# A change to a kernel

A Trainium2 kernel in raw Bass. Each change is traced through the code before it is run; then its result is given, and at the end why.

## The inputs

From the reference program:

~~~python
D_MODEL = 1024
BATCH = 1
SEQ = 512
DEPTH = 1
DEC_BATCH = 8
DEC_SEQ = 1
PAST_LEN = 1024
PAGE_SIZE = 128
LRU_WIDTH = D_MODEL // 2
LRU_BLOCKS = 8
LRU_BLOCK = LRU_WIDTH // LRU_BLOCKS
CONV_WIDTH = 4
LRU_C = 8.0
N_HEADS = 8
N_KV_HEADS = 2
HEAD_DIM = 64
Q_PER_KV = N_HEADS // N_KV_HEADS
ATTN_WIDTH = N_HEADS * HEAD_DIM
KV_WIDTH = N_KV_HEADS * HEAD_DIM
WINDOW = 128
BLOCK = 128
MIX_WIDTH = LRU_WIDTH + ATTN_WIDTH
IN_WIDTH = 2 * LRU_WIDTH + ATTN_WIDTH + 2 * KV_WIDTH
SPLITS = (LRU_WIDTH, 2 * LRU_WIDTH, 2 * LRU_WIDTH + ATTN_WIDTH, 2 * LRU_WIDTH + ATTN_WIDTH + KV_WIDTH)
N_GROUPS = 4
EXPERTS_PER_GROUP = 8
N_EXPERTS = N_GROUPS * EXPERTS_PER_GROUP
TOP_K = 2
D_EXPERT = D_MODEL // 4
DEEPNORM_ALPHA = (2.0 * DEPTH) ** 0.25
DEEPNORM_BETA = (8.0 * DEPTH) ** -0.25
LN_EPS = 1e-5
RMS_EPS = 1e-6
kernel_name = 'hymba_rglru_swa_sink_hier_moe_deepnorm_step'
~~~

The reference program's inputs, by name, type and shape:

~~~text
x_prompt: float32 [1, 512, 1024]
x_sample: float32 [8, 1, 1024]
c_prompt: float32 [1, 1024]
c_sample: float32 [8, 1024]
state_conv: float32 [1, 8, 3, 512]
state_h: float32 [1, 8, 512]
cache_k: float32 [1, 8, 128, 2, 64]
cache_v: float32 [1, 8, 128, 2, 64]
w_ada: float32 [1, 1024, 6144]
b_ada: float32 [1, 6144]
w_in: float32 [1, 1024, 1792]
conv_w: float32 [1, 4, 512]
conv_b: float32 [1, 512]
w_rg_a: float32 [1, 8, 64, 64]
b_rg_a: float32 [1, 8, 64]
w_rg_x: float32 [1, 8, 64, 64]
b_rg_x: float32 [1, 8, 64]
lru_lambda: float32 [1, 512]
sinks: float32 [1, 8]
g_lru: float32 [1, 512]
g_attn: float32 [1, 512]
w_out: float32 [1, 1024, 1024]
ln1_g: float32 [1, 1024]
ln1_b: float32 [1, 1024]
w_group: float32 [1, 1024, 4]
b_group: float32 [1, 4]
w_router: float32 [1, 4, 1024, 8]
b_router: float32 [1, 4, 8]
w_gate: float32 [1, 32, 1024, 256]
w_up: float32 [1, 32, 1024, 256]
w_down: float32 [1, 32, 256, 1024]
ln2_g: float32 [1, 1024]
ln2_b: float32 [1, 1024]
~~~

## The kernel

This version passes the check below. Parts that the changes do not touch are left out, as marked.

~~~python
import concourse.bass as bass
from concourse import mybir
from contextlib import ExitStack
F32 = mybir.dt.float32
BF16 = mybir.dt.bfloat16
I32 = mybir.dt.int32
U32 = mybir.dt.uint32
ALU = mybir.AluOpType
ACT = mybir.ActivationFunctionType
AX = mybir.AxisListType
P = 128
D = 1024
KD = D // P
T = 512
NS = 8
NT = T + NS
TT = T // P
HALF = 256
NC = NS + 1
W = 512
FW = W // P
# ... lines 22 to 24 left out
NH, NKV, HD = 8, 2, 64
G = NH // NKV
WIN = 128
NG, EPG, NE = 4, 8, 32
DE = 256
NA, NB = EPG, (NE - EPG) // 2
# ... lines 31 to 41 stand in the diff
SCALE = HD ** -0.5
# ... lines 43 to 48 left out
def build(nc, A, O):
    ctx = ExitStack()
    with ctx:
        base = (nc.sbuf_base + 63) // 64 * 64
# ... lines 53 to 60 left out
        def row(name, shape, region, off, dt=F32):
            return place(name, shape, at[region] + off, dt)
        def small(name, shape, dt=F32):
            n = 1
            for s in shape[1:]:
                n *= s
            n *= 2 if dt == BF16 else 4
            t = place(name, shape, small_at[0], dt)
            small_at[0] += (n + 31) // 32 * 32
            assert small_at[0] <= nc.sbuf_usable_end, small_at
            return t
        late_at = [27648]
        def late(name, shape, dt=F32):
            n = 4
            for d in shape[1:]:
                n *= d
            t = row(name, shape, "w", late_at[0], dt)
            late_at[0] += (n + 31) // 32 * 32
            assert late_at[0] <= size["w"]
            return t
        x_tok = row("x_tok", [P, TT + 1, D], "x", 0)
        hT = row("hT", [P, KD, NT], "h", 0)
        yT = row("yT", [P, 2 * FW, NT], "y", 0)
# ... lines 84 to 90 left out
        wrg = row("wrg", [P, 2, FW, P], "w", 21792)
# ... lines 92 to 103 stand in the diff
        ps = row("ps", [P, 2, WIN + 1], "m", 12320)
# ... lines 105 to 108 left out
        knv = row("knv", [NS, 2, P], "m", 16512)
# ... lines 110 to 116 stand in the diff
            row(f"ada_m{j}", [P, 2048], "m", 8192 * j)[:, :] for j in range(2)]
# ... lines 118 to 128 left out
        qT = row("qT", [P, FW, NT], "r", 71744)
# ... lines 130 to 139 left out
        LGT = row("LGT", [NG + NE, NT], "r", 90112)
        rs = row("rs", [P, 264], "r", 96448)
# ... lines 142 to 148 stand in the diff
        yout = row("yout", [P, 2, D], "w", 0)
        ident = small("ident", [P, P])
# ... lines 151 to 153 left out
        ones = small("ones", [P, 32])
        iota_e = small("iota_e", [P, NE])
        iota_i = small("iota_i", [P, NE], I32)
# ... lines 157 to 162 stand in the diff
        tail_in = small("tail_in", [P, FW, 20])
        sinks8 = small("sinks8", [P, 2, NH])
# ... lines 165 to 171 left out
        rT = small("rT", [P, TT + 1, 2])
        brt = small("brt", [NG + NE, 1])
# ... lines 174 to 179 stand in the diff
        rank = small("rank", [P, TT + 1, 2])
        slot = small("slot", [P, TT + 1, 2], U32)
        umax = late("umax", [P, NU])
        unum_i = late("unum_i", [P, 2, NU], I32)
        unum = late("unum", [P, NU])
        uend = late("uend", [P, NU])
# ... lines 186 to 194 stand in the diff
        cand = row("cand", [P, TT + 1, NE], "y", 13152)
# ... lines 196 to 200 left out
        rank_i = late("rank_i", [P, 2, TT + 1, 2], I32)
        shift_i = late("shift_i", [P, TT + 1, 2], I32)
# ... lines 203 to 218 stand in the diff
        h_dram = nc.dram_tensor("h_dram", (NT, D), F32).ap()
        x1_dram = nc.dram_tensor("x1_dram", (NT, D), F32).ap()
        y_dram = nc.dram_tensor("y_dram", (2 * NT, D), F32).ap()
        table = nc.dram_tensor("table", (P * NSTEP, 2), I32).ap()
        def sem(name):
            return ctx.enter_context(nc.semaphore(name))
        c_in, x_in, small_in, kv_in, brow_in, wrg_in = (sem(n) for n in ("c_in", "x_in", "small_in", "kv_in", "brow_in", "wrg_in"))
        ada_in = [sem(f"ada_in{i}") for i in range(4)]
# ... lines 227 to 235 stand in the diff
        small_ps, small_ready = sem("small_ps"), sem("small_ready")
        ada_used, m_ready, m_stored = sem("ada_used"), sem("m_ready"), sem("m_stored")
        mT_ps, mT_ready = sem("mT_ps"), sem("mT_ready")
        h_v, h_a = sem("h_v"), sem("h_a")
        win_ps, zin_ready = sem("win_ps"), sem("zin_ready")
        xc_ready, gate_ps, gate_tanh, decay_ready = sem("xc_ready"), sem("gate_ps"), sem("gate_tanh"), sem("decay_ready")
        bnorm_ready, broot_ready, lru_done, gelu_ready = sem("bnorm_ready"), sem("broot_ready"), sem("lru_done"), sem("gelu_ready")
# ... lines 243 to 246 left out
        snb_ready, sexp_done, sP_ready, sPT_ps, sPT_ready, sO_ps, sO_stored = (sem(n) for n in (
# ... lines 248 to 250 left out
        PT_ps, PT_ready, O_ps, O_stored = (sem(n) for n in ("PT_ps", "PT_ready", "O_ps", "O_stored"))
        sq_ready, ss_sum_ps, ms_ready, rs_ready, rT_ready = (sem(n) for n in (
            "sq_ready", "ss_sum_ps", "ms_ready", "rs_ready", "rT_ready"))
        yg_ready, L_ps, A_ps, L_ready, A_used = (sem(n) for n in (
            "yg_ready", "L_ps", "A_ps", "L_ready", "A_used"))
        var_ready, std_ready, norm_ready, xhat_ready, x1_ready, h2_ready = (sem(n) for n in (
            "var_ready", "std_ready", "norm_ready", "xhat_ready", "x1_ready", "h2_ready"))
        h2_stored, x1_stored = [sem("h2_stored0"), sem("h2_stored1")], sem("x1_stored")
        h2T_ps, h2T_v, h2T_a, lgT_ps, lgT_ready, lg_ps = (sem(n) for n in (
            "h2T_ps", "h2T_v", "h2T_a", "lgT_ps", "lgT_ready", "lg_ps"))
        top_ready, top_exp, hot_ready, rank_ps, rows_ready, slot_ready = (sem(n) for n in (
            "top_ready", "top_exp", "hot_ready", "rank_ps", "rows_ready", "slot_ready"))
# ... lines 263 to 272 stand in the diff
        dve_step, act_step, pool_step = sem("dve_step"), sem("act_step"), sem("pool_step")
# ... lines 274 to 278 left out
        TILES = [(t, P) for t in range(TT)] + [(TT, NS)]
# ... lines 280 to 289 left out
        def _(sp):
# ... lines 291 to 299 left out
            for n, c in enumerate(WCH):
# ... lines 301 to 303 left out
                if n == 3:
# ... lines 305 to 311 left out
                    sp.dma_start(O[6][0, :, 0:CW - 2, :], A["state_conv"][0, :, 1:CW - 1, :]).then_inc(cache_done, 16)
            def load_expert(e, to, got, got_down, parts=(True, True)):
                g, u_, d = (w[e].rearrange("p k f -> p (k f)") for w in (wg_d, wu_d, wd_d))
                if parts[0]:
                    sp.dma_start(to[:, 0:KD * DE], g).then_inc(got, 16)
                    sp.dma_start(to[:, KD * DE:GU], u_).then_inc(got, 16)
# ... lines 318 to 326 stand in the diff
                for g in range(4):
# ... lines 328 to 356 left out
            for i, t, n in MIX:
# ... lines 358 to 360 left out
                sp.dma_start(x1_dram[t * P:t * P + n, :], x_tok[0:n, t, :]).then_inc(x1_stored, 16)
# ... lines 362 to 364 left out
            sp.wait_ge(lg_ps, 1)
# ... lines 366 to 378 stand in the diff
                    parts = (half == 0, half == 1)
                    if kind == "A":
# ... lines 381 to 402 left out
        def _(pool):
            steps = [0]
            def link(ins):
                steps[0] += 1
                ins.then_inc(pool_step, 1)
                pool.wait_ge(pool_step, steps[0])
            def step(ins):
                steps[0] += 1
                ins.then_inc(pool_step, 1)
# ... lines 412 to 484 left out
            for rows_, n, got in ((mod, P, None), (smod, NS, smod_in)):
# ... lines 486 to 489 left out
                pool.tensor_tensor(rows_[0:n, 1, :], rows_[0:n, 1, :], mod[0:n, 3, :], ALU.mult).then_inc(rows_ready, 1)
# ... lines 491 to 500 stand in the diff
            for t, n in TILES:
                for c in range(2):
                    pool.indirect_dma_start(table[:, :], bass.IndirectOffsetOnAxis(ap=slot[0:n, t, c:c + 1], axis=0),
                                            pair_id[0:n, t, c, :], None, bounds_check=P * NSTEP - 1,
                                            oob_is_err=False).then_inc(tab_done, 16)
# ... lines 506 to 508 left out
            pool.dma_start(idx_all[:, :, :], table.rearrange("(p s) w -> p s w", s=NSTEP)).then_inc(idx_in, 16)
            pool.wait_ge(idx_in, 16)
            def counted(*values):
# ... lines 512 to 563 stand in the diff
            def link(ins):
                steps[0] += 1
                ins.then_inc(act_step, 1)
                act.wait_ge(act_step, steps[0])
            act.wait_ge(c_in, 32)
            act.activation(csil[:, :], crow[:, :], ACT.Silu).then_inc(csil_ready, 1)
# ... lines 570 to 659 left out
            def exps(b):
# ... lines 661 to 663 left out
                for h in range(NH):
                    act.activation(Pm[b % 3][:, h, keys], Pm[b % 3][:, h, keys], ACT.Exp, scale=SCALE,
                                   bias=nb[:, b % 2, h:h + 1], accum_out=sums[:, b % 2, h:h + 1]).then_inc(exp_done, 1)
            def pt_count(b):
                return 0 if b == 0 else 2 + 4 * (b - 1)
            def evacuate_PT(b):
                first = pt_count(b)
                kbs = (0, 1) if b else (1,)
                for n, (kb, kv) in enumerate((kb, kv) for kv in range(NKV) for kb in kbs):
                    act.wait_ge(PT_ps, first + n + 1)
# ... lines 674 to 688 stand in the diff
                act.wait_ge(L_ps, i + 1)
                if i >= 2:
                    act.wait_ge(h2_ready, i - 1)
                for c in range(2):
                    src = B[c][:, :] if t < TT else B[7][32 * c:32 * c + n, :]
                    act.activation(u[0:n, i % 2, c * 512:(c + 1) * 512], src, ACT.Copy, scale=rT[0:n, t, 0:1]).then_inc(L_ready, 1)
# ... lines 695 to 712 left out
            act.activation(gt[:, 1, :, :], gt[:, 0, :, :], ACT.Exp).then_inc(top_exp, 1)
# ... lines 714 to 752 stand in the diff
            def link(ins):
                steps[0] += 1
                ins.then_inc(dve_step, 1)
                dve.wait_ge(dve_step, steps[0])
            def step(ins):
                steps[0] += 1
                ins.then_inc(dve_step, 1)
            def settle():
                dve.wait_ge(dve_step, steps[0])
# ... lines 762 to 921 left out
            def store_O(b):
# ... lines 923 to 930 stand in the diff
                            step(i)
            for b in range(TT + 2):
# ... lines 933 to 938 left out
# ... lines 939 to 953 stand in the diff
                        dve.tensor_scalar(yT[:, f, :], yT[:, f, :], par[:, 32 + f:33 + f], None, ALU.mult).then_inc(yg_ready, 1)
                if b >= 2:
                    store_O(b - 2)
                if b == 3:
# ... lines 958 to 965 stand in the diff
# ... lines 966 to 971 left out
            def layer_norm_stats(src, n, i):
                for c in range(2):
                    step(dve.bn_stats(bn[0:n, c, :], src[:, c * 512:(c + 1) * 512]))
                settle()
                link(dve.bn_aggr(mv[0:n, :], bn[0:n, :, :].rearrange("p a b -> p (a b)")))
                dve.tensor_scalar(st1[0:n, 0:1], mv[0:n, 1:2], LN_EPS, None, ALU.add).then_inc(var_ready, 1)
                dve.wait_ge(std_ready, i + 1)
                link(dve.reciprocal(st1[0:n, 2:3], st1[0:n, 1:2]))
                dve.scalar_tensor_tensor(out=st1[0:n, 3:4], in0=mv[0:n, 0:1], scalar=-1.0, in1=st1[0:n, 2:3],
                                         op0=ALU.mult, op1=ALU.mult).then_inc(norm_ready, 1)
# ... lines 982 to 1100 left out
            step(dve.tensor_reduce(sunit[:, 0, :], past[:, :, 0:NA], AX.X, ALU.add))
            link(dve.tensor_reduce(sunit[:, 1, :], past[:, :, NA:NU], AX.X, ALU.add))
# ... lines 1103 to 1165 stand in the diff
            pe.wait_ge(csil_ready, 1)
# ... lines 1167 to 1301 left out
            def weigh(b):
# ... lines 1303 to 1305 left out
                for kv in range(NKV):
                    pe.wait_ge(P_ready if kv else Pv_ready, G * (b + 1))
                    for kb in kbs:
                        if first + n >= 2:
                            pe.wait_ge(PT_ready, first + n - 1)
                        for g in range(G):
                            last = pe.transpose(B[4 + n % 2][:, g * P:(g + 1) * P],
                                                Pm[b % 3][:, kv * G + g, kb * P:(kb + 1) * P], ident[:, :])
                        last.then_inc(PT_ps, 1)
# ... lines 1315 to 1320 stand in the diff
                        last = pe.matmul(B[6][64 * kv:64 * kv + 64, :], vtok[:, b - 1 + kb, 64 * kv:64 * kv + 64],
                                         PT[:, kb, kv, :], start=(kb == kbs[0]), stop=(kb == 1))
# ... lines 1323 to 1334 left out
            for b in range(NS):
                pe.matmul(B[5][:, 32 * b:32 * b + 32], knv[:, 1, :], pnd[:, b // 4, 32 * (b % 4):32 * (b % 4) + 32], start=True, stop=False)
                last = pe.matmul(B[5][:, 32 * b:32 * b + 32], vc[:, b, :], psT[:, b // 4, 32 * (b % 4):32 * (b % 4) + 32],
# ... lines 1338 to 1344 stand in the diff
                if b + 2 < TT:
# ... lines 1346 to 1353 left out
            pe.wait_ge(yg_ready, FW)
            pe.wait_ge(wout_in, 16)
            first_lru_part(0)
# ... lines 1357 to 1376 stand in the diff
                            pe.wait_ge(A_used if g else L_ready, 2 * (i if i < TT else i - 1))
# ... lines 1378 to 1402 left out
            def logits(bank, c0, cn):
# ... lines 1404 to 1409 stand in the diff
                if i < TT - 1:
# ... lines 1411 to 1429 left out
            for t in range(TT + 1):
                for t2 in range(t):
# ... lines 1432 to 1468 stand in the diff
                            pe.wait_ge(dA_in[a], need_a)
                            pe.wait_ge(dB_in[b], need_b)
                            for k in range(2):
                                for c in range(2):
                                    dn = GU + k * D + c * 512
                                    for g, w in enumerate(lanes(a, b)):
                                        last = pe.matmul(B[5 + c][32 * g:32 * g + 32, :], zT[:, k, 32 * g:32 * g + 32],
# ... lines 1476 to 1489 stand in the diff
                if t >= 2:
# ... lines 1491 to 1502 left out
def kernel(**inputs):
# ... lines 1504 to 1507 left out
    arrays, A, O = {}, {}, []
# ... lines 1509 to 1511 left out
        A[name] = nc.dram_tensor(f"in_{name}", a.shape, mybir.dt.from_np(a.dtype), kind="ExternalInput").ap()
    for i, shape in enumerate(_OUTS):
        O.append(nc.dram_tensor(f"out_{i}", shape, F32, kind="ExternalOutput").ap())
# ... lines 1515 to 1517 left out
~~~

## The check

Each version is built for the chip and then run in the instruction-level simulator with its race detector on. The run must end, and the outputs must be finite and agree with the reference within bounds. A version can fail by a data race, a semaphore race, a deadlock, NaN or inf, wrong values, a read of memory that it has not written, or a refusal by the build. The simulator fills memory that was never written with NaN and refuses most reads of bytes that still belong to an earlier tile.

## Change 1, to the kernel above

~~~diff
--- before.py
+++ after.py
@@ -31,11 +31,9 @@
 NU = NA + NB
 WA, WB = 64, 32
 MAXSTEP = max((2 * NT + (WA - 1) * NA) // WA, (2 * NT + (WB - 1) * NB) // WB)
-RING = 2
-AHEAD = 2
-TURNS = (MAXSTEP + RING - 1) // RING
-MINTURNS = max(NA, NB) // RING
-NSTEP = RING * TURNS + RING
+MINSTEP = max(NA, NB)
+NSTEP = MAXSTEP + 1
+ABUF, BBUF = 2, 2
 ALPHA = 2.0 ** 0.25
 LN_EPS = 1e-5
 RMS_EPS = 1e-6
@@ -92,12 +90,12 @@
         m_sb = row("m_sb", [P, 2, 512], "w", 25888)
         gel = row("gel", [P, FW, NT], "w", 0)
         wout = row("wout", [P, KD, D], "w", 0)
-        X = row("X", [P, RING, D], "w", 0)
-        XT = row("XT", [P, 2, KD, P], "w", 16384)
+        X = row("X", [P, D], "y", 0)
+        XT = row("XT", [P, KD, P], "y", 8192)
         silu_g = row("silu_g", [P, DE], "w", 24576)
         z = row("z", [P, DE], "w", 25600)
         zT = row("zT", [P, 2, P], "w", 26624)
-        yo = row("yo", [P, RING, D], "y", 0)
+        yo = row("yo", [P, D], "y", 4096)
         kc = row("kc", [P, NS, P], "m", 0)
         kbT = row("kbT", [P, NS, WIN + 1], "m", 4096)
         vc = row("vc", [P, NS, P], "m", 8224)
@@ -110,7 +108,7 @@
         klast = row("klast", [P, P], "m", 17536)
         tails = row("tails", [20, FW, P], "m", 18048)
         mod = row("mod", [P, 5, D], "m", 0)
-        sq = row("sq", [P, 2 * FW, NT], "h", 0)
+        sq = row("sq", [P, FW, NT], "h", 0)
         smod = row("smod", [NS, 4, D], "h", 0)
         ada = row("ada", [P, 4, 2048], "r", 0)
         first = [ada[:, j, :] for j in range(4)] + [row(f"ada_w{j}", [P, 2048], "w", 8192 * j)[:, :] for j in range(2)] + [
@@ -142,7 +140,7 @@
         gb = row("gb", [P, D], "r", 67584)
         EXW = 2 * KD * DE + 2 * D
         GU = 2 * KD * DE
-        wA = [row("wA0", [P, 1, EXW], "r", 0), row("wA1", [P, 1, EXW], "r", 4 * EXW)]
+        wA = [row("wA0", [P, EXW], "r", 0), row("wA1", [P, EXW], "r", 4 * EXW)]
         wB = [row("wB0", [P, 2, EXW], "x", 0), row("wB1", [P, 2, EXW], "r", 8 * EXW)]
         yy = row("yy", [P, TT + 1, 2, D], "r", 0)
         wdiag = row("wdiag", [P, TT + 1, 2, P], "r", 65536)
@@ -157,6 +155,7 @@
         pair_id = small("pair_id", [P, TT + 1, 2, 2], I32)
         bsel = small("bsel", [P, 2, NS])
         par = small("par", [P, 40])
+        gA = small("gA", [P, G])
         stT = small("stT", [P, FW, 32])
         sp4 = small("sp4", [P, 2, FW])
         spt = small("spt", [P, 6, FW])
@@ -174,6 +173,8 @@
         bn = small("bn", [P, 2, 6])
         mv = small("mv", [P, 2])
         st1 = small("st1", [P, 4])
+        st2 = small("st2", [P, TT + 1, 4])
+        eps2 = small("eps2", [P, 1])
         hot = small("hot", [P, TT + 1, NE], BF16)
         wt = small("wt", [P, TT + 1, 2])
         oh = small("oh", [P, TT + 1, 2, NE])
@@ -186,9 +187,9 @@
         uend_i = late("uend_i", [P, NU], I32)
         ubase = late("ubase", [P, NE])
         base_of = late("base_of", [P, TT + 1, 2])
-        sgrid_i = row("sgrid_i", [P, NSTEP], "y", 0, I32)
-        sgrid = row("sgrid", [P, NSTEP], "y", 512)
-        past = row("past", [P, NSTEP, NU], "y", 4096)
+        sgrid_i = row("sgrid_i", [P, NSTEP], "y", 4096, I32)
+        sgrid = row("sgrid", [P, NSTEP], "y", 4608)
+        past = row("past", [P, NSTEP, NU], "y", 5120)
         ohb = row("ohb", [P, (TT + 1) * 2, NE], "y", 10496)
         LG = row("LG", [P, TT + 1, NG + NE], "y", 11776)
         le = row("le", [P, TT + 1, NE], "y", 12512)
@@ -203,16 +204,16 @@
         wide = late("wide", [P, TT + 1, 2])
         unit_i = late("unit_i", [P, 2, NSTEP], I32)
         round_i = late("round_i", [P, 2, NSTEP], I32)
-        odd_i = late("odd_i", [P, 2, NSTEP], I32)
+        place_i = late("place_i", [P, 2, NSTEP], I32)
         arm_i = late("arm_i", [P, NSTEP], I32)
         wneed = late("wneed", [P, 2, NSTEP], I32)
         steps_i = late("steps_i", [P, 1], I32)
         steps_f = late("steps_f", [P, 1])
-        more_i = late("more_i", [P, 2, 2 * RING], I32)
-        more = late("more", [P, 2 * RING])
+        ends_f = late("ends_f", [P, 2])
+        ends_i = late("ends_i", [P, 2], I32)
         idx_all = late("idx_all", [P, NSTEP, 2], I32)
-        gidx = late("gidx", [P, RING], I32)
-        sidx = late("sidx", [P, RING], I32)
+        gidx = late("gidx", [P, 1], I32)
+        sidx = late("sidx", [P, 1], I32)
         mark = small("mark", [P, 1])
         B = [ctx.enter_context(nc.psum_tensor(f"B{i}", [P, 512], F32)) for i in range(8)]
         m_dram = nc.dram_tensor("m_dram", (NC, 6, D), F32).ap()
@@ -227,9 +228,8 @@
         ada2_in = [sem(f"ada2_in{i}") for i in range(4)]
         win_in = [sem(f"win_in{i}") for i in range(3)]
         wout_in, mod_in, smod_in, lnp_in, wr_in = (sem(n) for n in ("wout_in", "mod_in", "smod_in", "lnp_in", "wr_in"))
-        wA_in, wB_in = ada_in[0:2], ada_in[2:4]
-        dA_in, dB_in = [sem(f"dA_in{i}") for i in range(2)], [sem(f"dB_in{i}") for i in range(2)]
-        ADA = 32
+        wA_in, wB_in = [sem(f"wA_in{i}") for i in range(ABUF)], [sem(f"wB_in{i}") for i in range(BBUF)]
+        dA_in, dB_in = [sem(f"dA_in{i}") for i in range(ABUF)], [sem(f"dB_in{i}") for i in range(BBUF)]
         consts, kz_zero = sem("consts"), sem("kz_zero")
         csil_ready, cT_ps, cT_ready = sem("csil_ready"), sem("cT_ps"), sem("cT_ready")
         xT_ps, xT_v, xT_a, xs_ps = sem("xT_ps"), sem("xT_v"), sem("xT_a"), sem("xs_ps")
@@ -263,10 +263,10 @@
         tab_init, tab_done, count_ps, steps_ready = (sem(n) for n in (
             "tab_init", "tab_done", "count_ps", "steps_ready"))
         idx_in, idx_ready = sem("idx_in"), sem("idx_ready")
-        X_in = [sem(f"X_in{j}") for j in range(RING)]
+        X_in = sem("X_in")
         XT_ps, XT_v, XT_a, gu_ps, silu_done, z_ready, zT_ps, zT_ready, y_ps, y_v, y_a = (sem(n) for n in (
             "XT_ps", "XT_v", "XT_a", "gu_ps", "silu_done", "z_ready", "zT_ps", "zT_ready", "y_ps", "y_v", "y_a"))
-        y_out = [sem(f"y_out{j}") for j in range(RING)]
+        y_out = sem("y_out")
         experts_done, yy_in, out_ready, out_done = sem("experts_done"), [sem(f"yy_in{i}") for i in range(TT + 1)], sem("out_ready"), [sem("out_done0"), sem("out_done1")]
         wdiag_ready, ysum_ps, gated = (sem(n) for n in ("wdiag_ready", "ysum_ps", "gated"))
         state_done, cache_done = sem("state_done"), sem("cache_done")
@@ -318,9 +318,9 @@
                 if parts[1]:
                     sp.dma_start(to[:, GU:EXW], d).then_inc(got_down, 32)
             def load_a(i, parts=(True, True)):
-                load_expert(i, wA[i % 2][:, 0, :], wA_in[i % 2], dA_in[i % 2], parts)
+                load_expert(i, wA[i % ABUF], wA_in[i % ABUF], dA_in[i % ABUF], parts)
             def load_b(i, q, parts=(True, True)):
-                load_expert(NA + 2 * i + q, wB[i % 2][:, q, :], wB_in[i % 2], dB_in[i % 2], parts)
+                load_expert(NA + 2 * i + q, wB[i % BBUF][:, q, :], wB_in[i % BBUF], dB_in[i % BBUF], parts)
             md = m_dram.rearrange("i a n -> i (a n)")
             def store_modulation(r, rows_):
                 sp.wait_ge(m_ready, 2 * r)
@@ -366,13 +366,13 @@
             sp.wait_ge(h2_stored[0], 16 * (TT // 2 + 1))
             sp.wait_ge(h2_stored[1], 16 * (TT // 2))
             load_b(1, 0)
-            sp.wait_ge(X_in[AHEAD - 1], 16)
+            sp.wait_ge(X_in, 16)
             load_b(1, 1)
             for n, a in ((3, "ln2_g"), (4, "ln2_b")):
                 sp.dma_start(mod[:, n, :], A[a].broadcast_to((P, D))).then_inc(lnp_in, 16)
             sp.wait_ge(steps_ready, 1)
             for kind, i in LOADS:
-                before = (i - 2) if kind == "A" else NA + i - 2
+                before = (i - ABUF) if kind == "A" else NA + i - BBUF
                 last_step = sp.value_load(uend_i[0:1, before:before + 1], min_val=1, max_val=MAXSTEP)
                 for half, done in enumerate((gu_ps, y_ps)):
                     sp.wait_ge(done, last_step)
@@ -491,10 +491,8 @@
             pool.wait_ge(tab_init, 16)
             pool.wait_ge(L_ps, TT + 1)
             pool.wait_ge(A_ps, TT)
-            step(pool.memset(X[:, :, :], 0.0))
+            step(pool.memset(X[:, :], 0.0))
             step(pool.iota(sgrid_i[:, :], pattern=[[1, NSTEP]], base=0, channel_multiplier=0))
-            link(pool.iota(more_i[:, 0, :], pattern=[[AHEAD, 2], [-1, RING]], base=RING - 1, channel_multiplier=0))
-            step(pool.tensor_copy(more[:, :], more_i[:, 0, :]))
             link(pool.tensor_copy(sgrid[:, :], sgrid_i[:, :]))
             pool.memset(mark[:, :], 0.0).then_inc(rows_ready, 1)
             pool.wait_ge(slot_ready, 1)
@@ -512,52 +510,36 @@
                 values = [v if isinstance(v, int) else pool.to_reg(v) for v in values]
                 pool.wait_ge(tab_init, 16)
                 return values if len(values) > 1 else values[0]
-            def gather(j, s, n):
-                pool.tensor_copy(gidx[:, j:j + 1], idx_all[:, bass.ds(s, 1), 0]).then_inc(idx_ready, 1)
+            def gather(s, n):
+                pool.tensor_copy(gidx[:, :], idx_all[:, bass.ds(s, 1), 0]).then_inc(idx_ready, 1)
                 pool.wait_ge(idx_ready, counted(n + 1))
-                pool.indirect_dma_start(X[:, j, :], None, h_dram[:, :],
-                                        bass.IndirectOffsetOnAxis(ap=gidx[:, j:j + 1], axis=0),
-                                        bounds_check=NT - 1, oob_is_err=False).then_inc(X_in[j], 16)
-            def scatter(j, s):
+                pool.indirect_dma_start(X[:, :], None, h_dram[:, :], bass.IndirectOffsetOnAxis(ap=gidx[:, :], axis=0),
+                                        bounds_check=NT - 1, oob_is_err=False).then_inc(X_in, 16)
+            def scatter(s):
                 outputs = counted(s + 2)
                 pool.wait_ge(y_v, outputs)
                 pool.wait_ge(y_a, outputs)
-                pool.tensor_copy(sidx[:, j:j + 1], idx_all[:, bass.ds(s, 1), 1]).then_inc(idx_ready, 1)
-                pool.wait_ge(idx_ready, counted(AHEAD + 2 * s + 2))
-                pool.indirect_dma_start(y_dram[:, :], bass.IndirectOffsetOnAxis(ap=sidx[:, j:j + 1], axis=0),
-                                        yo[:, j, :], None, bounds_check=2 * NT - 1,
-                                        oob_is_err=False).then_inc(y_out[j], 16)
-            def one(i, j):
-                s = RING * i + j
+                pool.tensor_copy(sidx[:, :], idx_all[:, bass.ds(s, 1), 1]).then_inc(idx_ready, 1)
+                pool.wait_ge(idx_ready, counted(2 * s + 3))
+                pool.indirect_dma_start(y_dram[:, :], bass.IndirectOffsetOnAxis(ap=sidx[:, :], axis=0),
+                                        yo[:, :], None, bounds_check=2 * NT - 1, oob_is_err=False).then_inc(y_out, 16)
+            def one(s):
                 pool.wait_ge(XT_ps, counted(2 * s + 2))
-                gather((j + AHEAD) % RING, s + AHEAD, AHEAD + 2 * s)
-                scatter(j, s)
-            for s in range(AHEAD):
-                gather(s, s, s)
-            for j in range(RING):
-                one(0, j)
-            with pool.Fori(1, MINTURNS) as i:
-                for j in range(RING):
-                    one(i, j)
+                gather(s + 1, 2 * s + 1)
+                scatter(s)
+            gather(0, 0)
+            one(0)
+            with pool.Fori(1, MINSTEP) as s:
+                one(s)
             pool.wait_ge(steps_ready, 1)
-            nsteps = pool.value_load(steps_i[0:1, 0:1], min_val=RING * MINTURNS, max_val=MAXSTEP)
-            with pool.Fori(MINTURNS, TURNS) as i:
-                for j in range(RING):
-                    with pool.If(nsteps > RING * i + j):
-                        one(i, j)
-            ends = [pool.value_load(more_i[0:1, 0, j:j + 1], min_val=16 * MINTURNS, max_val=16 * (TURNS + 2)) for j in range(2 * RING)]
-            for j in range(RING):
-                pool.wait_ge(y_out[j], ends[j])
-                pool.wait_ge(X_in[j], ends[RING + j])
+            nsteps = pool.value_load(steps_i[0:1, 0:1], min_val=MINSTEP, max_val=MAXSTEP)
+            with pool.Fori(MINSTEP, MAXSTEP) as s:
+                with pool.If(nsteps > s):
+                    one(s)
+            ends = [pool.value_load(ends_i[0:1, j:j + 1], min_val=16 * MINSTEP, max_val=16 * (MAXSTEP + 1)) for j in range(2)]
+            pool.wait_ge(y_out, ends[0])
+            pool.wait_ge(X_in, ends[1])
             pool.tensor_tensor(mark[:, :], mark[:, :], mark[:, :], ALU.add).then_inc(experts_done, 1)
-            pool.wait_ge(lnp_in, 96)
-            for t, n in TILES[:TT]:
-                f = yy[0:n, t, 0, :]
-                pool.wait_ge(xhat_ready, TT + 2 + t)
-                link(pool.tensor_tensor(f, f, mod[0:n, 3, :], ALU.mult))
-                if t >= 2:
-                    pool.wait_ge(out_done[t % 2], 16 * (t // 2))
-                pool.tensor_tensor(yout[0:n, t % 2, :], f, mod[0:n, 4, :], ALU.add).then_inc(out_ready, 1)
         @block.scalar
         def _(act):
             steps = [0]
@@ -674,15 +656,17 @@
                     if b and n == 0:
                         act.wait_ge(O_ps, b)
                     act.activation(PT[:, kb, kv, :], B[4 + n % 2][:, :], ACT.Copy).then_inc(PT_ready, 1)
+            def squares(b):
+                act.wait_ge(O_stored, 2 * (b + 1))
+                act.activation(qT[:, :, b * P:(b + 1) * P], B[6][:, :].rearrange("p (g q) -> p g q", q=P), ACT.Square).then_inc(sq_ready, 1)
             for b in range(TT + 1):
                 if b < TT:
                     exps(b)
+                if b >= 2:
+                    squares(b - 2)
                 if b >= 1:
                     evacuate_PT(b - 1)
-            act.wait_ge(sO_stored, 2)
-            act.wait_ge(O_stored, 2 * TT)
-            for f in range(FW, 2 * FW):
-                act.activation(sq[:, f, :], yT[:, f, :], ACT.Square).then_inc(sq_ready, 1)
+            squares(TT - 1)
             act.wait_ge(ms_ready, 1)
             act.activation(rs[:, :], rs[:, :], ACT.Sqrt).then_inc(rs_ready, 1)
             def mixer_out(i, t, n):
@@ -714,39 +698,36 @@
             act.wait_ge(top_ready, 2)
             act.activation(col[:, 5, :], col[:, 4, :], ACT.Exp).then_inc(top_exp, 1)
             act.activation(st1[:, 1:2], st1[:, 0:1], ACT.Copy).then_inc(y_a, 1)
-            def copy_XT(s, n):
+            def copy_XT(n):
                 act.wait_ge(XT_ps, 2 * n + 2)
-                act.activation(XT[:, s % 2, 4:8, :], B[1][:, :].rearrange("p (k m) -> p k m", m=P), ACT.Copy).then_inc(XT_a, 1)
-            def one(i, j, first):
-                n = RING * i + j
+                act.activation(XT[:, 4:8, :], B[1][:, :].rearrange("p (k m) -> p k m", m=P), ACT.Copy).then_inc(XT_a, 1)
+            def one(n, first):
                 act.wait_ge(gu_ps, n + 1)
-                act.activation(silu_g[:, :], B[2 + j % 2][:, 0:DE], ACT.Silu).then_inc(silu_done, 1)
+                act.activation(silu_g[:, :], B[2][:, 0:DE], ACT.Silu).then_inc(silu_done, 1)
                 act.wait_ge(zT_ps, n + 1)
                 act.activation(zT[:, :, :], B[4][:, 0:2 * P].rearrange("p (k m) -> p k m", m=P), ACT.Copy).then_inc(zT_ready, 1)
-                copy_XT(j + 1, n + 1)
+                copy_XT(n + 1)
                 act.wait_ge(y_ps, n + 1)
                 if not first:
-                    act.wait_ge(y_out[j], 16 * i)
-                act.activation(yo[:, j, 512:D], B[6][:, :], ACT.Copy).then_inc(y_a, 1)
-            copy_XT(0, 0)
-            for j in range(RING):
-                one(0, j, True)
-            with act.Fori(1, MINTURNS) as i:
-                for j in range(RING):
-                    one(i, j, False)
-            nsteps = act.value_load(steps_i[0:1, 0:1], min_val=RING * MINTURNS, max_val=MAXSTEP)
-            with act.Fori(MINTURNS, TURNS) as i:
-                for j in range(RING):
-                    with act.If(nsteps > RING * i + j):
-                        one(i, j, False)
-            def xhat2(t, n):
+                    act.wait_ge(y_out, 16 * n)
+                act.activation(yo[:, 512:D], B[6][:, :], ACT.Copy).then_inc(y_a, 1)
+            copy_XT(0)
+            one(0, True)
+            with act.Fori(1, MINSTEP) as n:
+                one(n, False)
+            nsteps = act.value_load(steps_i[0:1, 0:1], min_val=MINSTEP, max_val=MAXSTEP)
+            with act.Fori(MINSTEP, MAXSTEP) as n:
+                with act.If(nsteps > n):
+                    one(n, False)
+            def row_stats(t, n):
+                f, spare = yy[0:n, t, 0, :], yy[0:n, t, 1, :]
                 act.wait_ge(var_ready, TT + 2 + t)
-                act.activation(st1[0:n, 1:2], st1[0:n, 0:1], ACT.Sqrt).then_inc(std_ready, 1)
-                act.wait_ge(norm_ready, TT + 2 + t)
-                act.activation(yy[0:n, t, 0, :], yy[0:n, t, 0, :], ACT.Identity, scale=st1[0:n, 2:3],
-                               bias=st1[0:n, 3:4]).then_inc(xhat_ready, 1)
-            for t in range(TT + 1):
-                xhat2(*TILES[t])
+                link(act.activation(spare, f, ACT.Copy, accum_out=st2[0:n, t, 0:1]))
+                link(act.activation(st2[0:n, t, 1:2], st2[0:n, t, 0:1], ACT.Copy, scale=-1.0 / D))
+                link(act.activation(spare, f, ACT.Square, bias=st2[0:n, t, 1:2], accum_out=st2[0:n, t, 0:1]))
+                act.activation(st2[0:n, t, 2:3], st2[0:n, t, 0:1], ACT.Sqrt, scale=1.0 / D, bias=eps2[0:n, :]).then_inc(std_ready, 1)
+            for t, n in TILES:
+                row_stats(t, n)
         @block.vector
         def _(dve):
             steps = [0]
@@ -923,8 +904,9 @@
                 dve.wait_ge(O_ps, b + 1)
                 for kv in range(NKV):
                     for half in range(2):
-                        i = dve.tensor_copy(yT[64 * half:64 * half + 64, FW + 2 * kv:FW + 2 * kv + 2, b * P:(b + 1) * P],
-                                            B[6][64 * kv:64 * kv + 64, :].rearrange("p (g q) -> p g q", q=P)[:, half::2, :])
+                        i = dve.tensor_tensor(yT[64 * half:64 * half + 64, FW + 2 * kv:FW + 2 * kv + 2, b * P:(b + 1) * P],
+                                              B[6][64 * kv:64 * kv + 64, :].rearrange("p (g q) -> p g q", q=P)[:, half::2, :],
+                                              gA[64 * kv:64 * kv + 64, half::2].rearrange("p (g q) -> p g q", q=1).broadcast_to((HD, 2, P)), ALU.mult)
                         if half:
                             i.then_inc(O_stored, 1)
                         else:
@@ -939,15 +921,26 @@
                 if 1 <= b <= TT:
                     denominators(b - 1)
                 if b == 1:
+                    for kv in range(NKV):
+                        for half in range(2):
+                            step(dve.tensor_copy(gA[HD * kv:HD * kv + HD, half::2],
+                                                 par[HD * half:HD * half + HD, 32 + FW + 2 * kv:32 + FW + 2 * kv + 2]))
+                    settle()
                     dve.wait_ge(sO_ps, 1)
                     for kv in range(NKV):
                         for half in range(2):
-                            i = dve.tensor_copy(yT[64 * half:64 * half + 64, FW + 2 * kv:FW + 2 * kv + 2, T:NT].rearrange("p i b -> p b i"),
-                                                B[5][64 * kv:64 * kv + 64, 0:NS * 32].rearrange("p (b h) -> p b h", h=32)[:, :, kv * G + half:(kv + 1) * G:2])
+                            heads = B[5][64 * kv:64 * kv + 64, 0:NS * 32].rearrange("p (b h) -> p b h", h=32)[:, :, kv * G + half:(kv + 1) * G:2]
+                            i = dve.tensor_tensor(yT[64 * half:64 * half + 64, FW + 2 * kv:FW + 2 * kv + 2, T:NT].rearrange("p i b -> p b i"), heads,
+                                                  gA[64 * kv:64 * kv + 64, half::2].rearrange("p (b g) -> p b g", b=1).broadcast_to((HD, NS, 2)), ALU.mult)
                             if half:
                                 i.then_inc(sO_stored, 1)
                             else:
                                 step(i)
+                    for kv in range(NKV):
+                        heads = B[5][64 * kv:64 * kv + 64, 0:NS * 32].rearrange("p (b h) -> p b h", h=32)[:, :, kv * G:(kv + 1) * G]
+                        dve.tensor_copy(qT[64 * kv:64 * kv + 64, :, T:NT].rearrange("p g b -> p b g"), heads).then_inc(sO_stored, 1)
+                    dve.wait_ge(sO_stored, 4)
+                    link(dve.tensor_tensor(qT[:, :, T:NT], qT[:, :, T:NT], qT[:, :, T:NT], ALU.mult))
                 if b == 2:
                     dve.wait_ge(sq_ready, FW)
                     for f in range(FW):
@@ -958,8 +951,6 @@
                     modulation(2)
             dve.wait_ge(ss_sum_ps, 1)
             dve.tensor_scalar(rs[:, :], B[4][:, 0:264], 1.0 / W, RMS_EPS, ALU.mult, ALU.add).then_inc(ms_ready, 1)
-            for f in range(FW, 2 * FW):
-                dve.tensor_scalar(yT[:, f, :], yT[:, f, :], par[:, 32 + f:33 + f], None, ALU.mult).then_inc(yg_ready, 1)
             dve.wait_ge(rs_ready, 1)
             dve.reciprocal(rs[:, :], rs[:, :]).then_inc(rs_ready, 1)
             dve.wait_ge(ss_sum_ps, 2)
@@ -1103,63 +1094,70 @@
             step(dve.tensor_scalar(unit_i[:, 0, :], sunit[:, 0, :], float(NA - 1), None, ALU.min))
             link(dve.tensor_scalar(unit_i[:, 1, :], sunit[:, 1, :], float(NB - 1), None, ALU.min))
             step(dve.tensor_scalar(round_i[:, :, :], unit_i[:, :, :], 1, None, ALU.arith_shift_right))
-            link(dve.tensor_scalar(odd_i[:, :, :], unit_i[:, :, :], 1, None, ALU.bitwise_and))
-            step(dve.scalar_tensor_tensor(out=arm_i[:, :], in0=odd_i[:, 0, :], scalar=2.0, in1=odd_i[:, 1, :],
+            link(dve.tensor_scalar(place_i[:, :, :], unit_i[:, :, :], 1, None, ALU.bitwise_and))
+            step(dve.scalar_tensor_tensor(out=arm_i[:, :], in0=place_i[:, 0, :], scalar=float(BBUF), in1=place_i[:, 1, :],
                                           op0=ALU.mult, op1=ALU.add))
             step(dve.tensor_scalar(wneed[:, 0, :], round_i[:, 0, :], 32.0, 32.0, ALU.mult, ALU.add))
             step(dve.tensor_scalar(wneed[:, 1, :], round_i[:, 1, :], 64.0, 64.0, ALU.mult, ALU.add))
             link(dve.tensor_tensor(steps_f[:, :], uend[:, NA - 1:NA], uend[:, NU - 1:NU], ALU.max))
             step(dve.tensor_copy(steps_i[:, :], steps_f[:, :]))
-            link(dve.tensor_scalar(more_i[:, 1, :], more[:, :], steps_f[:, 0:1], None, ALU.add))
-            link(dve.tensor_scalar(more_i[:, 1, :], more_i[:, 1, :], 1, None, ALU.arith_shift_right))
-            link(dve.tensor_scalar(more_i[:, 0, :], more_i[:, 1, :], 16.0, None, ALU.mult))
+            step(dve.tensor_scalar(ends_f[:, 0:1], steps_f[:, :], 16.0, None, ALU.mult))
+            link(dve.tensor_scalar(ends_f[:, 1:2], steps_f[:, :], 16.0, 16.0, ALU.mult, ALU.add))
+            step(dve.tensor_copy(ends_i[:, :], ends_f[:, :]))
             step(dve.memset(mark[:, :], 0.0))
             dve.memset(st1[:, 2:3], 0.0).then_inc(steps_ready, 1)
             dve.memset(st1[:, 3:4], 0.0).then_inc(y_v, 1)
             dve.wait_ge(steps_ready, 1)
-            def copy_XT(s, n):
+            def copy_XT(n):
                 dve.wait_ge(XT_ps, 2 * n + 1)
-                dve.tensor_copy(XT[:, s % 2, 0:4, :], B[0][:, :].rearrange("p (k m) -> p k m", m=P)).then_inc(XT_v, 1)
-            def one(i, j, first):
-                n = RING * i + j
+                dve.tensor_copy(XT[:, 0:4, :], B[0][:, :].rearrange("p (k m) -> p k m", m=P)).then_inc(XT_v, 1)
+            def one(n, first):
                 dve.wait_ge(silu_done, n + 1)
-                if not (first and j == 0):
+                if not first:
                     dve.wait_ge(zT_ps, n)
-                dve.tensor_tensor(z[:, :], silu_g[:, :], B[2 + j % 2][:, DE:2 * DE], ALU.mult).then_inc(z_ready, 1)
-                copy_XT(j + 1, n + 1)
+                dve.tensor_tensor(z[:, :], silu_g[:, :], B[2][:, DE:2 * DE], ALU.mult).then_inc(z_ready, 1)
+                copy_XT(n + 1)
                 dve.wait_ge(y_ps, n + 1)
                 if not first:
-                    dve.wait_ge(y_out[j], 16 * i)
-                dve.tensor_copy(yo[:, j, 0:512], B[5][:, :]).then_inc(y_v, 1)
-            copy_XT(0, 0)
-            for j in range(RING):
-                one(0, j, True)
-            with dve.Fori(1, MINTURNS) as i:
-                for j in range(RING):
-                    one(i, j, False)
-            nsteps = dve.value_load(steps_i[0:1, 0:1], min_val=RING * MINTURNS, max_val=MAXSTEP)
-            with dve.Fori(MINTURNS, TURNS) as i:
-                for j in range(RING):
-                    with dve.If(nsteps > RING * i + j):
-                        one(i, j, False)
+                    dve.wait_ge(y_out, 16 * n)
+                dve.tensor_copy(yo[:, 0:512], B[5][:, :]).then_inc(y_v, 1)
+            copy_XT(0)
+            one(0, True)
+            with dve.Fori(1, MINSTEP) as n:
+                one(n, False)
+            nsteps = dve.value_load(steps_i[0:1, 0:1], min_val=MINSTEP, max_val=MAXSTEP)
+            with dve.Fori(MINSTEP, MAXSTEP) as n:
+                with dve.If(nsteps > n):
+                    one(n, False)
             for t, n in TILES:
                 for c in range(2):
                     dve.tensor_scalar(wdiag[0:n, t, c, 0:n], ident[0:n, 0:n], wt[0:n, t, c:c + 1], None, ALU.mult).then_inc(wdiag_ready, 1)
+            step(dve.memset(eps2[:, :], LN_EPS))
             dve.wait_ge(lnp_in, 96)
-            for t, n in TILES:
+            def gated_sum(t, n):
                 f = yy[0:n, t, 0, :]
                 for c in range(2):
                     dve.wait_ge(ysum_ps, 2 * t + c + 1)
                     gate = mod[:, 0, c * 512:(c + 1) * 512] if t < TT else smod[0:NS, 3, c * 512:(c + 1) * 512]
                     dve.tensor_tensor(f[:, c * 512:(c + 1) * 512], B[2 * (t % 2) + c][0:n, :], gate, ALU.mult).then_inc(gated, 1)
                 dve.wait_ge(gated, 2 * (t + 1))
-                link(dve.scalar_tensor_tensor(out=f, in0=x_tok[0:n, t, :], scalar=ALPHA, in1=f, op0=ALU.mult, op1=ALU.add))
-                layer_norm_stats(f, n, TT + 1 + t)
-            dve.wait_ge(xhat_ready, 2 * (TT + 1))
-            link(dve.tensor_tensor(f, f, mod[0:NS, 3, :], ALU.mult))
-            dve.wait_ge(out_done[0], 16 * (TT // 2))
-            dve.wait_ge(out_ready, TT)
-            dve.tensor_tensor(yout[0:NS, 0, :], f, mod[0:NS, 4, :], ALU.add).then_inc(out_ready, 1)
+                settle()
+                dve.scalar_tensor_tensor(out=f, in0=x_tok[0:n, t, :], scalar=ALPHA, in1=f, op0=ALU.mult, op1=ALU.add).then_inc(var_ready, 1)
+            def scaled(t, n):
+                f = yy[0:n, t, 0, :]
+                dve.wait_ge(std_ready, TT + 2 + t)
+                link(dve.reciprocal(st2[0:n, t, 3:4], st2[0:n, t, 2:3]))
+                link(dve.scalar_tensor_tensor(out=f, in0=f, scalar=st2[0:n, t, 1:2], in1=mod[0:n, 3, :],
+                                              op0=ALU.add, op1=ALU.mult))
+                if t >= 2:
+                    dve.wait_ge(out_done[t % 2], 16 * (t // 2))
+                dve.scalar_tensor_tensor(out=yout[0:n, t % 2, :], in0=f, scalar=st2[0:n, t, 3:4], in1=mod[0:n, 4, :],
+                                         op0=ALU.mult, op1=ALU.add).then_inc(out_ready, 1)
+            for t, n in TILES:
+                gated_sum(t, n)
+                if t:
+                    scaled(*TILES[t - 1])
+            scaled(*TILES[TT])
         @block.tensor
         def _(pe):
             pe.wait_ge(consts, 2)
@@ -1315,6 +1313,7 @@
                         n += 1
                 if b:
                     pe.wait_ge(O_stored, 2 * b)
+                    pe.wait_ge(sq_ready, FW + b)
                 pe.wait_ge(PT_ready, first + n)
                 for kb in kbs:
                     for kv in range(NKV):
@@ -1338,7 +1337,7 @@
                                  start=False, stop=True)
             last.then_inc(sO_ps, 1)
             pe.wait_ge(m_ready, 2)
-            pe.wait_ge(sO_stored, 2)
+            pe.wait_ge(sO_stored, 4)
             for b in range(TT):
                 if b < 3:
                     modulation(range(2 * KD + (0, 4, 6)[b], 2 * KD + (4, 6, 8)[b]))
@@ -1357,20 +1356,18 @@
             pe.wait_ge(PT_ready, pt_count(TT))
             for f in range(FW):
                 for g in range(2):
-                    pe.wait_ge(sq_ready, 4 * g + f + 1 if g == 0 else 2 * FW)
+                    pe.wait_ge(sq_ready, f + 1 if g == 0 else FW + TT)
+                    if g:
+                        pe.wait_ge(O_stored, 2 * TT)
                     for h in range(2):
                         j = 2 * g + h
-                        last = pe.matmul(B[4][32 * j:32 * j + 32, 0:264], ones[:, :], sq[:, 4 * g + f, h * HALF:h * HALF + 264],
+                        last = pe.matmul(B[4][32 * j:32 * j + 32, 0:264], ones[:, :], (sq, qT)[g][:, f, h * HALF:h * HALF + 264],
                                          start=(f == 0), stop=(f == FW - 1))
             last.then_inc(ss_sum_ps, 1)
             first_lru_part(1)
-            pe.wait_ge(rs_ready, 2)
-            for c in range(2):
-                pe.transpose(B[5][:, c * P:(c + 1) * P], rs[:, c * P:(c + 1) * P], ident[:, :])
-            pe.transpose(B[5][0:NS, 2 * P:3 * P], rs[:, 2 * P:2 * P + NS], ident[:, :]).then_inc(ss_sum_ps, 1)
             def project_out(i, t, n, groups=(0, 1)):
                 if t == 0:
-                    pe.wait_ge(yg_ready, 2 * FW)
+                    pe.wait_ge(O_stored, 2 * TT)
                 if t < TT:
                     for g in groups:
                         if i:
@@ -1404,6 +1401,10 @@
                 for k in range(KD):
                     last = pe.matmul(B[bank][0:NG + NE, 0:cn], wr[:, k, :], h2T[:, k, c0:c0 + cn], start=(k == 0), stop=(k == KD - 1))
                 last.then_inc(lgT_ps, 1)
+            pe.wait_ge(rs_ready, 2)
+            for c in range(2):
+                pe.transpose(B[5][:, c * P:(c + 1) * P], rs[:, c * P:(c + 1) * P], ident[:, :])
+            pe.transpose(B[5][0:NS, 2 * P:3 * P], rs[:, 2 * P:2 * P + NS], ident[:, :]).then_inc(ss_sum_ps, 1)
             project_out(*MIX[0], groups=(1,))
             for i in range(1, TT):
                 project_out(*MIX[i])
@@ -1432,37 +1433,36 @@
                     pe.matmul(B[7][:, t * NE:(t + 1) * NE], ones_bf[:, :], hot[:, t2, :], start=(t2 == 0), stop=False)
                 last = pe.matmul(B[7][:, t * NE:(t + 1) * NE], tri[:, :], hot[:, t, :], start=(t == 0), stop=True)
             last.then_inc(rank_ps, 1)
-            def transpose_X(j, i, half):
+            def transpose_X(half):
                 for k in range(4 * half, 4 * half + 4):
-                    last = pe.transpose(B[half][:, (k % 4) * P:(k % 4 + 1) * P], X[:, j, k::KD], ident[:, :])
+                    last = pe.transpose(B[half][:, (k % 4) * P:(k % 4 + 1) * P], X[:, k::KD], ident[:, :])
                 last.then_inc(XT_ps, 1)
             def lanes(a, b):
-                return [wA[a][:, 0, :], wA[a][:, 0, :], wB[b][:, 0, :], wB[b][:, 1, :]]
-            def one(i, j):
-                n = RING * i + j
-                arm = pe.value_load(arm_i[0:1, bass.ds(n, 1)], min_val=0, max_val=3)
-                need_a = pe.value_load(wneed[0:1, 0, bass.ds(n, 1)], min_val=32, max_val=16 * NA)
+                return [wA[a], wA[a], wB[b][:, 0, :], wB[b][:, 1, :]]
+            def one(n):
+                arm = pe.value_load(arm_i[0:1, bass.ds(n, 1)], min_val=0, max_val=ABUF * BBUF - 1)
+                need_a = pe.value_load(wneed[0:1, 0, bass.ds(n, 1)], min_val=32, max_val=16 * NA + 16)
                 need_b = pe.value_load(wneed[0:1, 1, bass.ds(n, 1)], min_val=64, max_val=32 * NB)
-                for a in range(2):
-                    for b in range(2):
-                        with pe.If(arm == 2 * a + b):
+                for a in range(ABUF):
+                    for b in range(BBUF):
+                        with pe.If(arm == BBUF * a + b):
                             pe.wait_ge(XT_v, n + 1)
                             pe.wait_ge(XT_a, n + 1)
-                            pe.wait_ge(wA_in[a], need_a + ADA)
-                            pe.wait_ge(wB_in[b], need_b + ADA)
+                            pe.wait_ge(wA_in[a], need_a)
+                            pe.wait_ge(wB_in[b], need_b)
                             for k in range(KD):
                                 for g, w in enumerate(lanes(a, b)):
                                     gu = w[:, 0:GU].rearrange("p (c k f) -> p c k f", c=2, k=KD)
-                                    last = pe.matmul(B[2 + j % 2][32 * g:32 * g + 32, :], XT[:, j % 2, k, 32 * g:32 * g + 32],
+                                    last = pe.matmul(B[2][32 * g:32 * g + 32, :], XT[:, k, 32 * g:32 * g + 32],
                                                      gu[:, :, k, :], start=(k == 0), stop=(k == KD - 1))
                             last.then_inc(gu_ps, 1)
-                            pe.wait_ge(X_in[(j + 1) % RING], 16 * i + 16 + (16 if j == RING - 1 else 0))
-                            transpose_X((j + 1) % RING, i, 0)
+                            pe.wait_ge(X_in, 16 * n + 32)
+                            transpose_X(0)
                             pe.wait_ge(z_ready, n + 1)
                             for k in range(2):
                                 last = pe.transpose(B[4][:, k * P:(k + 1) * P], z[:, k::2], ident[:, :])
                             last.then_inc(zT_ps, 1)
-                            transpose_X((j + 1) % RING, i, 1)
+                            transpose_X(1)
                             pe.wait_ge(zT_ready, n + 1)
                             pe.wait_ge(y_v, n + 1)
                             pe.wait_ge(y_a, n + 1)
@@ -1476,14 +1476,13 @@
                                                          w[:, dn:dn + 512], start=(k == 0), stop=(k == 1))
                             last.then_inc(y_ps, 1)
             pe.wait_ge(steps_ready, 1)
-            pe.wait_ge(X_in[0], 16)
-            transpose_X(0, 0, 0)
-            transpose_X(0, 0, 1)
-            nsteps = pe.value_load(steps_i[0:1, 0:1], min_val=RING * MINTURNS, max_val=MAXSTEP)
-            with pe.Fori(0, TURNS) as i:
-                for j in range(RING):
-                    with pe.If(nsteps > RING * i + j):
-                        one(i, j)
+            pe.wait_ge(X_in, 16)
+            transpose_X(0)
+            transpose_X(1)
+            nsteps = pe.value_load(steps_i[0:1, 0:1], min_val=MINSTEP, max_val=MAXSTEP)
+            with pe.Fori(0, MAXSTEP) as n:
+                with pe.If(nsteps > n):
+                    one(n)
             pe.wait_ge(wdiag_ready, 2 * (TT + 1))
             for t, n in TILES:
                 pe.wait_ge(yy_in[t], 48 if t < 4 else 32)
~~~

### Trace

1. The diff in order.
 - Constants: RING, AHEAD and TURNS go; MINSTEP, ABUF and BBUF come in.
 - Placements: X, XT and yo become single, in "y" at 0, 8192 and 4096. sq shrinks to FW rows, wA loses a dimension, and sgrid_i, sgrid and past move to y 4096, 4608 and 5120.
 - New smalls gA, st2, eps2; late ends_f/ends_i replace more/more_i.
 - Semaphores: own wA_in/wB_in without the ADA offset; single X_in and y_out.
 - SP: buffer indices and one wait on X_in.
 - Pool: the more_i iota and copy go, the step loop is single, the final layer-norm block goes.
 - ACT: squares(b) into qT, single step loop, row_stats.
 - DVE: gain folded into the O stores through gA, sample squares, ends_i, single loop, gated_sum/scaled.
 - PE: new waits in weigh, qT in the sum of squares, rs transposes moved, single step loop.

2. Sizes. NA = 8, NB = 12, NU = 20. MAXSTEP = max(1544//64, 1412//32) = 44, NSTEP = 45, MINSTEP = 12. past is 3600 bytes, y 5120 to 8720, clear of ohb at 10496. X fills y 0 to 4096, yo 4096 to 8192, XT 8192 to 12288. The X memset follows `pool.wait_ge(L_ps, TT + 1)` and `pool.wait_ge(A_ps, TT)`, so yT has been read by then. XT covers the tail of past, ohb and part of LG. It is first written after XT_ps, which PE raises only after steps_ready, behind the DVE links that drain those readers. yo comes later still.

3. Expert weights. Unit 7 has round 3, so need_a = 128, under 144; unit 11 has round 5, so need_b = 384 = 32*NB. Each load_a gives 32 to wA_in and 32 to dA_in, and a B round gives 64. Fresh semaphores start at 0, so dropping ADA is consistent.

4. Does a single X overrun itself? gather(0) gives X_in 16. PE transposes both halves, XT_ps 2. Pool one(0) waits for 2, gathers step 1, then scatters. PE at n = 0 waits X_in 32. At n = 20 it waits 352, the 22nd gather, issued after XT_ps 42. The last trip, n = 43, needs gather 44, inside NSTEP 45. idx_ready runs 1, 2, 3, 4, 5 against waits 1, 2, 3, 4, 5. gidx is rewritten only after PE saw the preceding X_in. sidx is rewritten only after y_v, whose writer waited `y_out, 16 * n`. The totals 16*steps and 16*steps+16 match ends_i.

5. Single XT and B[2]. The next XT copies wait on transposes issued behind the gate matmuls; the Trainium skill's TensorE page says MATMULs complete in program order, so XT has been read. B[2] is rewritten at n+1 only after z_ready n+1, and z waits silu_done. B[0] and B[1] are guarded by XT_v and XT_a at n+1. z, zT, B[4] and yo have zT_ps, zT_ready and y_out. Pool gathers before it scatters, so PE's X_in wait makes no cycle.

6. Attention squares. sq_ready's first FW increments precede the DVE wait on FW at b == 2, which precedes store_O(0). squares(0) waits `O_stored, 2`, so the two groups of increments cannot mix. ACT reads B[6] only after the DVE reads of it, and PE's weigh(b) waits `sq_ready, FW + b`: no bank conflict. Cycle check: weigh(1) needs squares(0), which needs store_O(0), which needs weigh(0); the last, weigh(3), needs squares(2), at ACT trip 4. No cycle.

7. gA and samples. gA[64kv+d, half+2i] = par[64half+d, 32+FW+2kv+i], the gain of the yT row written. The operands are one PSUM and one SBUF input. settle() precedes the use. The sample squares in qT are linked before any O_stored increment, and PE waits `O_stored, 2 * TT` before reading qT. The sum over partitions and g covers every head.

8. Final norm. var_ready reaches TT+2+t. eps2 is settled before the first such increment. ACT links its accumulations; spare is yy row 1, already read by the ysum matmul. DVE forms (f - mean)*g, then times 1/std plus b. The yout waits are 16 at t = 2 and t = 3 and 32 at t = 4. Values agree.

9. The Pool preamble. Before, the order was `step(pool.iota(sgrid_i...))`, `link(pool.iota(more_i...))`, `step(pool.tensor_copy(more...))`, `link(pool.tensor_copy(sgrid...))`. The link on more_i waited for the count that included the sgrid_i iota, so it ordered that write before the copy. The removed line carries that wait away. Now it is `step(memset X)`, `step(iota sgrid_i)`, `link(pool.tensor_copy(sgrid[:, :], sgrid_i[:, :]))`. step only increments pool_step. link waits after issuing its own instruction.

10. Does anything else order the pair? No wait stands between the iota and the copy; the waits on L_ps and A_ps come earlier. The copy reads all 180 bytes per partition that the iota writes. The Trainium skill's GPSIMD page says completion does not hold back the next Pool instruction, and that a read of another core's partitions needs a semaphore. Here each core reads its own partitions, so that hazard does not literally apply. The page does not say, however, that a core's writes have landed before its next instruction reads them. The kernel links the same kind of Pool dependency elsewhere. By the printed lines, the read after write of sgrid_i has no semaphore order.

11. ends_i. `link(ends_f 1:2)` drains both ends_f writes before the copy. The copy completes ahead of the steps_ready increment on DVE's in-order queue, and Pool waits steps_ready before loading. Closed.

12. Weighing. The expert loop, squares and norm close. The unordered sgrid_i pair is there on every schedule and is met when the simulator reaches the Pool preamble. The forecast is a data race there, with doubt only over whether the detector takes a Pool instruction's own-partition read as ordered.

Verdict before the run: it fails with a data race (chance of passing: 40 in 100).

### Result

The version failed with a data race.

~~~text
RaceCondition: Single-core race (core 0)
READ(sgrid_i_163) without proper synchronization with prior op WRITE(sgrid_i_163) which is Pool instruction #88, but this READ is only synchronized with Pool instructions through #85.
Prior Instruction I-728 :  PL Iota out=[dt.int32@sgrid_i_163_set:[[45, 128], [1, 45]]] pattern=[[1, 45]] base=0 channel_multiplier=0  update:S[pool_step]++1
Current Instruction I-729 :  PL TensorCopy out=[dt.float32@sgrid_164_set:[[45, 128], [1, 45]]] in=[dt.int32@sgrid_i_163_set:[[45, 128], [1, 45]]]  update:S[pool_step]++1
~~~

## Trying a fix

Steps 9 and 10 of the trace found this fault. Pool instruction #88 is the iota that writes sgrid_i; the tensor_copy into sgrid reads it while synchronized only through #85. Turning that iota's `step` into `link` supplies the missing wait on pool_step.

~~~diff
--- before.py
+++ after.py
@@ -493,5 +493,5 @@
             pool.wait_ge(A_ps, TT)
             step(pool.memset(X[:, :], 0.0))
-            step(pool.iota(sgrid_i[:, :], pattern=[[1, NSTEP]], base=0, channel_multiplier=0))
+            link(pool.iota(sgrid_i[:, :], pattern=[[1, NSTEP]], base=0, channel_multiplier=0))
             link(pool.tensor_copy(sgrid[:, :], sgrid_i[:, :]))
             pool.memset(mark[:, :], 0.0).then_inc(rows_ready, 1)
~~~

The link makes Pool wait until pool_step holds every increment so far, the X memset's and the iota's included, before the copy issues. The helper counts the same increments as before, so later counts stay right and no cycle arises. The remaining risk is a second fault behind this one: the moved placements in y, the single X, XT and yo buffers, or the new row statistics have not yet been run. The trace closes those. Chance of passing: 72 in 100.

The patched version passed the check.

The pass confirms that the wait before the copy closes the race, and that no second fault hid behind it under this check; the patched version was not run on a chip. The patch cures the fault with a real wait. That wait also covers the X memset, as the removed `link` on more_i did, so at most the overlap of those three instructions is given up, and no part of the change.

## Why change 1 failed

The rule comes from the checker: a Pool write and a later Pool read of the same bytes need a counted wait or an explicit drain between them, even in program order. Before the change, the wait of `link(pool.iota(more_i[:, 0, :], ...))` supplied it, though that link named another buffer.

Harm on a chip is unclear: both operands start at partition 0, so each Q7 core reads the partitions it wrote itself, while the stale reads that the Trainium skill's GPSIMD page describes are of another core's partitions.

The trace in hindsight. The trace's forecast of a data race was right. Step 9 decided it, by naming the removed `link(pool.iota(more_i...` as the carrier of the wait; step 10 then found no other wait between the pair. The result settles the doubt left in step 12: the checker does not accept program order for a Pool read of its own core's partitions. Recounted, MAXSTEP is 44, NSTEP 45 and the copy reads 180 bytes per partition. The readers of ohb and LG in step 2, and the first FW sq_ready increments in step 6, rest on left-out lines; the patched version passed with those parts unchanged.

To carry over. When a change deletes a Pool instruction wrapped in `link`, check which earlier `step` writes its wait also covered, and whether a later Pool instruction still reads those bytes with no other wait in between, even where the deleted line names a different buffer.
